# Start of the expert phases: the wait on the second token gather ahead of the early expert weight loads, and the place of the second gather's transposes within phase 0's gate/up products

A Trainium2 kernel in raw Bass, reviewed for correctness before it was run.

## The reference

~~~python
import jax, jax.numpy as jnp
from jax import lax
import numpy as np
D_MODEL = 1024
BATCH = 1
SEQ = 512
DEPTH = 1
DEC_BATCH = 8
DEC_SEQ = 8
PAST_LEN = 4096
PAGE_SIZE = 128
RET_H = 4
RET_DK = 64
RET_DV = 128
DN_H = 4
DN_DK = 128
DN_DV = 128
CONV_W = 4
CHUNK = 64
ROPE_BASE = 10000.0
N_GROUPS = 4
EXPERTS_PER_GROUP = 4
N_EXPERTS = N_GROUPS * EXPERTS_PER_GROUP
TOP_K = 2
D_EXPERT = 256
PLE_DIM = 256
EPS = 1e-6
RET_QK = RET_H * RET_DK
RET_VW = RET_H * RET_DV
DN_QK = DN_H * DN_DK
DN_VW = DN_H * DN_DV
DN_CONV_CH = 2 * DN_QK + DN_VW
IN_WIDTHS = (RET_QK, RET_QK, RET_VW, RET_VW, DN_CONV_CH, DN_VW, DN_H, DN_H, D_MODEL, D_MODEL)
IN_COLS = sum(IN_WIDTHS)
kernel_name = "hybrid_retention_gdn_hmoe_step"
def _split_points():
    pts, acc = [], 0
    for w in IN_WIDTHS[:-1]:
        acc += w
        pts.append(acc)
    return pts
def rmsnorm(x, g):
    xf = x.astype(jnp.float32)
    y = xf * lax.rsqrt(jnp.mean(xf * xf, axis=-1, keepdims=True) + EPS)
    return (y * g.astype(jnp.float32)).astype(x.dtype)
def rms_plain(xf):
    return xf * lax.rsqrt(jnp.mean(xf * xf, axis=-1, keepdims=True) + EPS)
def l2norm(xf):
    return xf * lax.rsqrt(jnp.sum(xf * xf, axis=-1, keepdims=True) + EPS)
def rotary(x, pos):
    half = x.shape[-1] // 2
    inv = 1.0 / (ROPE_BASE ** (jnp.arange(half, dtype=jnp.float32) / half))
    ang = pos.astype(jnp.float32)[:, None] * inv[None, :]
    cos, sin = jnp.cos(ang), jnp.sin(ang)
    x1, x2 = x[..., :half], x[..., half:]
    return jnp.concatenate([x1 * cos - x2 * sin, x1 * sin + x2 * cos], axis=-1)
def chunk_len(L):
    return CHUNK if L % CHUNK == 0 else L
def to_chunks(x, c):
    B, H, L = x.shape[:3]
    x = x.reshape((B, H, L // c, c) + x.shape[3:])
    return jnp.moveaxis(x, 2, 0)
def from_chunks(x):
    x = jnp.moveaxis(x, 0, 2)
    return x.reshape((x.shape[0], x.shape[1], -1) + x.shape[4:])
def retention(q, k, v, log_gamma, s0):
    c = chunk_len(q.shape[2])
    idx = jnp.arange(c, dtype=jnp.float32)
    diff = idx[:, None] - idx[None, :]
    causal = diff >= 0
    lg = log_gamma[:, None, None]
    decay = jnp.where(causal, jnp.exp(jnp.where(causal, diff, 0.0) * lg), 0.0)
    q_dec = jnp.exp((idx + 1.0)[None, :] * log_gamma[:, None])
    k_dec = jnp.exp((c - 1.0 - idx)[None, :] * log_gamma[:, None])
    chunk_dec = jnp.exp(c * log_gamma)
    def step(s, inp):
        qc, kc, vc = inp
        scores = jnp.einsum('bhid,bhjd->bhij', qc, kc) * decay
        o = (jnp.einsum('bhij,bhjv->bhiv', scores, vc)
             + jnp.einsum('bhid,bhdv->bhiv', qc * q_dec[..., None], s))
        s = s * chunk_dec[:, None, None] + jnp.einsum('bhjd,bhjv->bhdv', kc * k_dec[..., None], vc)
        return s, o
    s, o = lax.scan(step, s0, (to_chunks(q, c), to_chunks(k, c), to_chunks(v, c)))
    return from_chunks(o), s
def gated_delta(q, k, v, g, beta, s0):
    c = chunk_len(q.shape[2])
    dv = v.shape[-1]
    incl = jnp.tril(jnp.ones((c, c), dtype=bool))
    strict = jnp.tril(jnp.ones((c, c), dtype=bool), k=-1)
    eye = jnp.eye(c, dtype=jnp.float32)
    def step(s, inp):
        qc, kc, vc, gc, bc = inp
        G = jnp.cumsum(gc, axis=-1)
        diff = G[..., :, None] - G[..., None, :]
        dec = jnp.where(incl, jnp.exp(jnp.where(incl, diff, 0.0)), 0.0)
        kk = jnp.einsum('bhid,bhjd->bhij', kc, kc)
        a_mat = jnp.where(strict, kk * dec * bc[..., :, None], 0.0)
        eG = jnp.exp(G)[..., None]
        rhs = jnp.concatenate([bc[..., None] * vc, bc[..., None] * eG * kc], axis=-1)
        sol = lax.linalg.triangular_solve(eye + a_mat, rhs, left_side=True, lower=True,
                                          unit_diagonal=True)
        u_mat, w_mat = sol[..., :dv], sol[..., dv:]
        delta = u_mat - jnp.einsum('bhid,bhdv->bhiv', w_mat, s)
        qk = jnp.einsum('bhid,bhjd->bhij', qc, kc) * dec
        o = (jnp.einsum('bhid,bhdv->bhiv', qc * eG, s)
             + jnp.einsum('bhij,bhjv->bhiv', qk, delta))
        g_last = G[..., -1:]
        s = (s * jnp.exp(g_last)[..., None]
             + jnp.einsum('bhjd,bhjv->bhdv', kc * jnp.exp(g_last - G)[..., None], delta))
        return s, o
    s, o = lax.scan(step, s0, (to_chunks(q, c), to_chunks(k, c), to_chunks(v, c),
                               to_chunks(g, c), to_chunks(beta, c)))
    return from_chunks(o), s
def hybrid_layer(h, p_l, s_ret, s_dn, s_conv, positions,
                 norm_mix, w_in, conv_w, dn_a_log, dn_dt_bias, dn_norm,
                 w_ret_up, w_dn_up, w_out,
                 norm_ffn, w_router_group, b_router_group, w_router_expert, b_router_expert,
                 w_gate_up, w_down, norm_ple, w_ple_gate, w_ple_proj):
    B, L, _ = h.shape
    dt = h.dtype
    f32 = jnp.float32
    def heads(t, n):
        return t.reshape(B, L, n, -1).transpose(0, 2, 1, 3).astype(f32)
    u = rmsnorm(h, norm_mix)
    proj = jnp.einsum('bld,de->ble', u, w_in)
    rq, rk, rv, rg, dqkv, dz, da, db, gate_a, gate_b = jnp.split(proj, _split_points(), axis=-1)
    q = rotary(heads(rq, RET_H), positions) * (RET_DK ** -0.5)
    k = rotary(heads(rk, RET_H), positions)
    v = heads(rv, RET_H)
    log_gamma = jnp.log(1.0 - 2.0 ** (-5.0 - jnp.arange(RET_H, dtype=f32)))
    o_r, s_ret_new = retention(q, k, v, log_gamma, s_ret.astype(f32))
    o_r = rms_plain(o_r).transpose(0, 2, 1, 3).reshape(B, L, RET_VW)
    o_r = o_r * jax.nn.silu(rg.astype(f32))
    branch_a = jnp.einsum('blv,vd->bld', o_r.astype(dt), w_ret_up)
    xpad = jnp.concatenate([s_conv.astype(dt), dqkv], axis=1)
    conv = xpad[:, 0:L] * conv_w[0]
    for j in range(1, CONV_W):
        conv = conv + xpad[:, j:j + L] * conv_w[j]
    conv = jax.nn.silu(conv.astype(f32))
    conv_new = xpad[:, L:]
    cq, ck, cv = jnp.split(conv, [DN_QK, 2 * DN_QK], axis=-1)
    qd = l2norm(heads(cq, DN_H)) * (DN_DK ** -0.5)
    kd = l2norm(heads(ck, DN_H))
    vd = heads(cv, DN_H)
    g = -jnp.exp(dn_a_log.astype(f32)) * jax.nn.softplus(da.astype(f32) + dn_dt_bias.astype(f32))
    beta = jax.nn.sigmoid(db.astype(f32))
    o_d, s_dn_new = gated_delta(qd, kd, vd, g.transpose(0, 2, 1), beta.transpose(0, 2, 1),
                                s_dn.astype(f32))
    o_d = rms_plain(o_d) * dn_norm.astype(f32)
    o_d = o_d.transpose(0, 2, 1, 3).reshape(B, L, DN_VW) * jax.nn.silu(dz.astype(f32))
    branch_b = jnp.einsum('blv,vd->bld', o_d.astype(dt), w_dn_up)
    merged = jax.nn.sigmoid(gate_a) * branch_a + jax.nn.sigmoid(gate_b) * branch_b
    h = h + jnp.einsum('bld,de->ble', merged, w_out)
    u = rmsnorm(h, norm_ffn)
    grp_logits = (jnp.einsum('bld,dg->blg', u, w_router_group) + b_router_group).astype(f32)
    grp_prob = jax.nn.softmax(grp_logits, axis=-1)
    grp = jnp.argmax(grp_logits, axis=-1)
    p_grp = jnp.take_along_axis(grp_prob, grp[..., None], axis=-1)
    exp_logits = (jnp.einsum('bld,de->ble', u, w_router_expert) + b_router_expert).astype(f32)
    exp_logits = exp_logits.reshape(B, L, N_GROUPS, EXPERTS_PER_GROUP)
    in_grp = jnp.take_along_axis(exp_logits, grp[..., None, None], axis=2)[..., 0, :]
    top_v, top_i = lax.top_k(in_grp, TOP_K)
    w_top = jax.nn.softmax(top_v, axis=-1) * p_grp
    expert_id = grp[..., None] * EXPERTS_PER_GROUP + top_i
    combine = jnp.sum(jax.nn.one_hot(expert_id, N_EXPERTS, dtype=f32) * w_top[..., None], axis=-2)
    combine = combine.astype(dt)
    moe = jnp.zeros_like(h)
    for e in range(N_EXPERTS):
        gu = jnp.einsum('bld,df->blf', u, w_gate_up[e])
        hid = jax.nn.silu(gu[..., :D_EXPERT]) * gu[..., D_EXPERT:]
        moe = moe + combine[..., e:e + 1] * jnp.einsum('blf,fd->bld', hid, w_down[e])
    h = h + moe
    u = rmsnorm(h, norm_ple)
    gate = jax.nn.sigmoid(jnp.einsum('bld,de->ble', u, w_ple_gate))
    h = h + gate * jnp.einsum('blp,pd->bld', p_l, w_ple_proj)
    return h, s_ret_new, s_dn_new, conv_new
def setup_inputs(seed: int = 0) -> dict:
    key = jax.random.key(seed)
    ks = jax.random.split(key, 32)
    f32 = jnp.float32
    def nrm(k, shape, scale):
        return jax.random.normal(k, shape, f32) * scale
    def gain(k, shape):
        return 1.0 + 0.05 * jax.random.normal(k, shape, f32)
    dt_init = jax.random.uniform(ks[11], (DEPTH, DN_H), f32, 0.001, 0.1)
    return {
        "x_prompt": nrm(ks[0], (BATCH, SEQ, D_MODEL), 1.0),
        "x_sample": nrm(ks[1], (DEC_BATCH, DEC_SEQ, D_MODEL), 1.0),
        "p_prompt": nrm(ks[2], (DEPTH, BATCH, SEQ, PLE_DIM), 1.0),
        "p_sample": nrm(ks[3], (DEPTH, DEC_BATCH, DEC_SEQ, PLE_DIM), 1.0),
        "state_ret": nrm(ks[4], (DEPTH, DEC_BATCH, RET_H, RET_DK, RET_DV), 0.5),
        "state_dn": nrm(ks[5], (DEPTH, DEC_BATCH, DN_H, DN_DK, DN_DV), 0.1),
        "state_conv": nrm(ks[6], (DEPTH, DEC_BATCH, CONV_W - 1, DN_CONV_CH), 0.5),
        "norm_mix": gain(ks[7], (DEPTH, D_MODEL)),
        "w_in": nrm(ks[8], (DEPTH, D_MODEL, IN_COLS), D_MODEL ** -0.5),
        "conv_w": nrm(ks[9], (DEPTH, CONV_W, DN_CONV_CH), CONV_W ** -0.5),
        "dn_a_log": jnp.log(jax.random.uniform(ks[10], (DEPTH, DN_H), f32, 1.0, 16.0)),
        "dn_dt_bias": jnp.log(jnp.expm1(dt_init)),
        "dn_norm": gain(ks[12], (DEPTH, DN_DV)),
        "w_ret_up": nrm(ks[13], (DEPTH, RET_VW, D_MODEL), RET_VW ** -0.5),
        "w_dn_up": nrm(ks[14], (DEPTH, DN_VW, D_MODEL), DN_VW ** -0.5),
        "w_out": nrm(ks[15], (DEPTH, D_MODEL, D_MODEL), D_MODEL ** -0.5),
        "norm_ffn": gain(ks[16], (DEPTH, D_MODEL)),
        "w_router_group": nrm(ks[17], (DEPTH, D_MODEL, N_GROUPS), D_MODEL ** -0.5),
        "b_router_group": nrm(ks[18], (DEPTH, N_GROUPS), 0.01),
        "w_router_expert": nrm(ks[19], (DEPTH, D_MODEL, N_EXPERTS), D_MODEL ** -0.5),
        "b_router_expert": nrm(ks[20], (DEPTH, N_EXPERTS), 0.01),
        "w_gate_up": nrm(ks[21], (DEPTH, N_EXPERTS, D_MODEL, 2 * D_EXPERT), D_MODEL ** -0.5),
        "w_down": nrm(ks[22], (DEPTH, N_EXPERTS, D_EXPERT, D_MODEL), D_EXPERT ** -0.5),
        "norm_ple": gain(ks[23], (DEPTH, D_MODEL)),
        "w_ple_gate": nrm(ks[24], (DEPTH, D_MODEL, D_MODEL), D_MODEL ** -0.5),
        "w_ple_proj": nrm(ks[25], (DEPTH, PLE_DIM, D_MODEL), PLE_DIM ** -0.5),
        "norm_final": gain(ks[26], (D_MODEL,)),
    }
def reference(x_prompt, x_sample, p_prompt, p_sample, state_ret, state_dn, state_conv,
              norm_mix, w_in, conv_w, dn_a_log, dn_dt_bias, dn_norm,
              w_ret_up, w_dn_up, w_out,
              norm_ffn, w_router_group, b_router_group, w_router_expert, b_router_expert,
              w_gate_up, w_down, norm_ple, w_ple_gate, w_ple_proj, norm_final):
    f32 = jnp.float32
    bp, lp = x_prompt.shape[0], x_prompt.shape[1]
    ls = x_sample.shape[1]
    pos_prompt = jnp.arange(lp, dtype=jnp.int32)
    pos_sample = PAST_LEN + jnp.arange(ls, dtype=jnp.int32)
    zero_ret = jnp.zeros((bp, RET_H, RET_DK, RET_DV), f32)
    zero_dn = jnp.zeros((bp, DN_H, DN_DK, DN_DV), f32)
    zero_conv = jnp.zeros((bp, CONV_W - 1, DN_CONV_CH), x_prompt.dtype)
    hp, hs = x_prompt, x_sample
    ret_p, dn_p, conv_p, ret_s, dn_s, conv_s = [], [], [], [], [], []
    for i in range(DEPTH):
        weights = (norm_mix[i], w_in[i], conv_w[i], dn_a_log[i], dn_dt_bias[i], dn_norm[i],
                   w_ret_up[i], w_dn_up[i], w_out[i],
                   norm_ffn[i], w_router_group[i], b_router_group[i], w_router_expert[i],
                   b_router_expert[i], w_gate_up[i], w_down[i], norm_ple[i], w_ple_gate[i],
                   w_ple_proj[i])
        hp, r_p, d_p, c_p = hybrid_layer(hp, p_prompt[i], zero_ret, zero_dn, zero_conv,
                                         pos_prompt, *weights)
        hs, r_s, d_s, c_s = hybrid_layer(hs, p_sample[i], state_ret[i], state_dn[i],
                                         state_conv[i], pos_sample, *weights)
        ret_p.append(r_p)
        dn_p.append(d_p)
        conv_p.append(c_p)
        ret_s.append(r_s)
        dn_s.append(d_s)
        conv_s.append(c_s)
    y_prompt = rmsnorm(hp, norm_final)
    y_sample = rmsnorm(hs, norm_final)
    ret_prompt = jnp.stack(ret_p, axis=0)
    dn_prompt = jnp.stack(dn_p, axis=0)
    conv_prompt = jnp.stack(conv_p, axis=0)
    ret_sample = jnp.stack(ret_s, axis=0)
    dn_sample = jnp.stack(dn_s, axis=0)
    conv_sample = jnp.stack(conv_s, axis=0)
    return (y_prompt, y_sample, ret_prompt, dn_prompt, conv_prompt, ret_sample, dn_sample, conv_sample)
_drawn_inputs = setup_inputs
def setup_inputs(seed=0):
    import zlib
    import numpy as np
    out = dict(_drawn_inputs(seed))
    spreads = {}
    factors = {'dn_norm': 2.898, 'b_router_expert': 13.169, 'norm_ple': 6.814, 'b_router_group': 5.124}
    for name, (base, spread) in spreads.items():
        noise = np.random.default_rng([zlib.crc32(name.encode()), seed]).standard_normal(out[name].shape)
        drawn = base * np.exp(spread * noise) if base else spread * noise
        out[name] = __import__('jax').numpy.asarray(drawn.astype(out[name].dtype))
    for name, factor in factors.items():
        out[name] = (out[name] * factor).astype(out[name].dtype)
    return out
~~~

## The kernel before

This version passed the check below.

Parts that the change does not touch are left out, as marked.

~~~python
from contextlib import ExitStack
import numpy as np
import concourse.bass as bass
from concourse import mybir
F32 = mybir.dt.float32
U32 = mybir.dt.uint32
ALU = mybir.AluOpType
ACT = mybir.ActivationFunctionType
AX = mybir.AxisListType
P = 128
D = 1024
KD = D // P
LP, NB, LS = 512, 8, 8
TOK = LP + NB * LS
NT = 5
HALF = TOK // 2
H = 4
RDK, DK, DV = 64, 128, 128
CW = 4
NCONV = 12
NG, NE_G, NEXP, DE = 4, 4, 16, 256
CAP, BS = 96, 32
NPH = NEXP * CAP // P
NOV = 32
SLOTS = NEXP * CAP + NOV * BS
PAST = 4096
EPS = 1e-6
CHUNK_W = 4096
RING = 3
GAMMA = [1.0 - 2.0 ** (-5.0 - h) for h in range(H)]
LEVELS = [2, 4, 8, 16, 32, 64]
LAST = [0, 1, 4, 2, 3]
HEADK = [(0, 1), (1, 2), (2, 4), (4, 6), (6, 8)]
ORDER = [4, 1, 0, 3, 2]
POS = {t: i for i, t in enumerate(ORDER)}
BIG = 3.0e38
NFAST = 8
FAST_BANK = [0, 1, 0, 2, 3, 2, 3]
# ... lines 39 to 51 left out
def constant_tables():
# ... lines 53 to 71 left out
    c["lev1t"] = np.tile(c["lev1"][:64].T, (2, 1))
    c["ident2"] = np.tile(np.eye(64, dtype=f), (2, 1))
# ... lines 74 to 106 left out
CHUNKS = ["qk", "v", "dq", "dk", "dv", "rg", "dz", "ga0", "ga1", "upr", "gb0", "gb1", "upd", "wo0", "wo1"]
# ... lines 108 to 199 left out
PAIR = {"ab", "tmv", "rS", "rO", "rN", "oN", "cv", "rg", "dz", "sUs", "wo"}
FIXED = {"ids", "wh", "wg", "sh", "tk", "pq"}
OWN = {"tmq", "ss", "xr"}
FAST = {"wx", "wy", "ux", "uy"}
KORD = [4, 5, 0, 1, 6, 7, 2, 3]
SINGLE = {"abT", "rt", "rtT", "cnt", "rTq", "rTk", "rO4", "rOt", "rU", "rUs", "gG", "gC", "gs", "gK", "gQ", "gA", "lY", "lX", "lT", "gV", "gk", "gW", "gU",
          "sD", "sDs", "sO", "sO4", "sOt", "sU", "x2a", "x2b", "x2c", "rank", "warm"}
CHUNK_OF = {"tmq": lambda s: 0, "tmv": lambda s: 1, "cv": lambda s: 2 + s[1] // 4, "rg": lambda s: 5, "dz": lambda s: 6,
            "wx": lambda s: (7, 8, 10, 11)[s[1] // 2], "wy": lambda s: (7, 8, 10, 11)[s[1] // 2], "ux": lambda s: (9, 12)[s[1]], "uy": lambda s: (9, 12)[s[1]],
            "wo": lambda s: 13 + s[2]}
ACT_EVAC = {"ss", "tmq", "tmv", "rTk", "rO", "sO", "rO4", "rOt", "sO4", "sOt", "cv", "rN", "oN", "rg", "gG", "gs", "ab", "x2a", "x2b", "rt", "gA", "lY", "gW", "gU", "dz",
            "wx", "ux", "pp"}
DVE_EVAC = {"xr", "abT", "rTq", "rS", "rU", "rUs", "gC", "gK", "gQ", "lX", "lT", "gV", "gk", "sD", "sDs", "sU", "sUs", "wo", "wy", "uy",
# ... lines 213 to 272 left out
def build(nc, a, o):
    plan = Plan()
    CAT, NCONST = const_layout()
    STEPS = plan.steps
    u_rows = nc.dram_tensor("u_rows", (TOK, D), F32, kind="Internal").ap()
    n_rows = nc.dram_tensor("n_rows", (2 * P, TOK), F32, kind="Internal").ap()
    y_slots = nc.dram_tensor("y_slots", (SLOTS, D), F32, kind="Internal").ap()
    with ExitStack() as ctx:
        def sb(name, shape, dt=F32):
            return ctx.enter_context(nc.sbuf_tensor(name, shape, dt))
        sems = {}
        def sem(name):
            if name not in sems:
                sems[name] = ctx.enter_context(nc.semaphore(name))
            return sems[name]
        const = sb("const", [P, NCONST])
        HEAD = 2 * P + 1
# ... lines 290 to 305 left out
        RINGO, UT, OR, CS, SQ, RR, MISC = 0, 12288, 16896, 19200, 26112, 27264, 28416
        BLK = MISC + 612
        MEM = BLK + 36 * 512
# ... lines 309 to 351 left out
        E_ = [(slot(8 + t) if t < 4 else slot(21)) for t in range(NT)]
        AT_ = [(slot(12 + t) if t < 4 else slot(21) + 256) for t in range(NT)]
        X_ = [(slot(16 + t) if t < 4 else slot(22)) for t in range(NT)]
        XT_ = [(slot(23 + t) if t < 4 else slot(31)) for t in range(NT)]
        Y_ = [(slot(27 + t) if t < 4 else slot(31) + 256) for t in range(NT)]
        MSK = [slot(32), slot(33)]
        A = [hb(Am_[t], t) for t in range(NT)]
        D2 = [hb(D2_[t], t) for t in range(NT)]
        E = [hb(E_[t], t, P) for t in range(NT)]
# ... lines 361 to 363 left out
        AD = [packed(AT_[t], t) for t in range(NT)]
        A21 = [view(AT_[t] + 256, H, 64, n=64) for t in range(4)]
        X = [packed(X_[t], t) for t in range(NT)]
        Gr = [hb(X_[t], t, P) for t in range(NT)]
        XT = [hb(XT_[t], t) for t in range(NT)]
        Y = [packed(Y_[t], t) for t in range(NT)]
        XD = [packed(Y_[t] + 256, t) if t < 4 else XT[t] for t in range(NT)]
        masked = [slot(32) + 256 * i for i in range(4)]
        U_ = [(slot(0 + t) if t < 4 else slot(34)) for t in range(NT)]
        U = [view(U_[t], H, DV, n=ntok(t)) for t in range(NT)]
        nwT = [hb(AT_[t], t, P) for t in range(NT)]
        KD_ = [(slot(16 + t) if t < 4 else slot(35)) for t in range(NT)]
# ... lines 376 to 419 left out
        SCR = RINGO + 8192
# ... lines 421 to 452 left out
        pos = sb("pos", [P, NT, 2])
        ov = sb("ov", [P, 4, NEXP])
        ovf = sb("ovf", [P, NOV + 1])
        ovi = sb("ovi", [P, NOV + 1], U32)
        ovu = sb("ovu", [P, 2, NEXP], U32)
        ovs = sb("ovs", [P, 3, 2 * NT])
        posu = sb("posu", [P, NT, 2], U32)
        placeu = sb("placeu", [P, 3, 2 * NT], U32)
        placef = kr[:, 0].rearrange("p t h -> p (t h)").rearrange("p (a b) -> p a b", a=2)
        ids = sb("ids", [P, NPH], U32)
        ids_ov = sb("ids_ov", [P, NOV], U32)
        idx1 = sb("idx1", [P, 1], U32)
        wcomb = sb("wcomb", [P, 2, NT])
        ms = sb("ms", [P, 3, NT])
        WB = [BLK + 6144, BLK, BLK + 12288, RINGO]
        w_gu_flat = [view(b, CHUNK_W) for b in WB]
        w_dn_flat = [view(b + 4096, 2 * D) for b in WB]
        w_gu = [view(b, KD, 2 * DE) for b in WB]
        w_dn = [view(b + 4096, 2, D) for b in WB]
        xg = [view(OR + D * i, D) for i in range(2)]
        xT = [view(SQ + D * i, KD, P) for i in range(2)]
        hid = [view(CS + 5120 + DE * i, DE) for i in range(2)]
        hT = [view(CS + 5632 + DE * i, 2, P) for i in range(2)]
        sgt = [view(CS + 6144 + DE * i, DE) for i in range(2)]
        yb = [view(UT + D * i, D) for i in range(2)]
        w_pg = [view(at, KD, 512) for at in (BLK, BLK + 12288)]
        ga = [[view(BLK + 8192 + 2048 * i + D * j, D) for j in range(2)] for i in range(2)]
        yout = [view(BLK + 4096 + D * i, D) for i in range(2)]
        nfin = view(BLK + 16384, D)
        sgp = [view(SQ + D * i, D) for i in range(2)]
        u3T = view(RINGO, KD, TOK)
        junk = view(CS + 5120, D)
        pair = [ctx.enter_context(nc.psum_tensor(f"pair{i}", [P, 2, 512], F32)) for i in range(2)]
        single = [ctx.enter_context(nc.psum_tensor(f"single{i}", [P, 512], F32)) for i in range(4)]
        sx_bank = [pair[i // 2][:, i % 2, :] for i in (0, 1, 2, 0, 3, 2, 3)]
        idp = [pair[0][:, 1, 0:2 * NEXP], pair[1][:, 1, 0:2 * NOV]]
        q_bank = [pair[t // 2][:, t % 2, :] for t in range(4)] + [single[0]]
        ss_bank = [single[1][:, 0:HALF], single[2][:, 0:HALF]]
        xr_bank = single[3]
        def fast_weights(g):
            w = ring[CHUNK_OF["wy"](("wy", g)) % RING].rearrange("p (k c) -> p k c", k=KD)
            lo, hi = (slice(256 * i + P * (g % 2), 256 * i + P * (g % 2) + P) for i in range(2))
            return [[w[:, 0:4, c], w[:, 4:8, c]] for c in (lo, hi)]
        def up_weights(r, cols):
            w = ring[CHUNK_OF["uy"](("uy", r)) % RING].rearrange("p (k c) -> p k c", k=H)
            return [[w[:, 0:2, c], w[:, 2:4, c]] for c in (cols, slice(512 + cols.start, 512 + cols.stop))]
        def up_rows(r, i, j):
            return (o_ret, o_dn)[r][:, 2 * i:2 * i + 2, HALF * j:HALF * j + HALF]
        def fast_bank(s):
            b = plan.buf[s]
            if s[0] in ("ux", "uy") and s[3] == 1:
                return pair[b // 2][:, b % 2, 0:HALF]
            return single[b][:, 0:HALF]
        def gate_wait(eng, r, m):
            g = 4 * r + 2 * (m // 4) + m % 2
            eng.wait_ge(sem("gate"), 2 * g + (1 if m % 4 >= 2 else 2))
            if m % 4 < 2:
                ev_wait(eng, ("wx", g, 2))
        def fast_rows(i, j):
            return uT[:, 4 * i:4 * i + 4, HALF * j:HALF * j + HALF]
        def fast_out(g):
            m = 4 * (g // 2) + g % 2
            return sg[:, m % 8, :], sg[:, (m + 2) % 8, :]
        def split(ap):
            return ap.rearrange("p (a b) -> p a b", a=2)
        def pair576(s):
            return pair[plan.buf[s]][:, :, 0:HALF]
        def halves(s, n, w):
            return pair[plan.buf[s]][0:n, :, 0:2 * w].rearrange("p c (h w) -> p c h w", h=2)
        def by_half(ap):
            return ap.rearrange("p (h c) w -> p c h w", c=2)
        def heads(s, n, w):
            return single[plan.buf[s]][0:n, 0:H * w].rearrange("p (h w) -> p h w", h=H)
        def tri(t):
            return C("tri") if t < 4 else C("tri_s", 64)
        def bc(ap, n, a_, w):
            return ap.unsqueeze(2).broadcast_to([n, a_, w])
        def bh(ap, n, w):
            return ap.unsqueeze(1).broadcast_to([n, H, w])
        s_mm = sem("mm_done")
        def ev(kind):
            return sem(evac_sem(kind))
        def mm_wait(eng, s):
            eng.wait_ge(s_mm, plan.mm[s])
        def ev_wait(eng, s):
            eng.wait_ge(ev(s[0]), plan.evac[s])
        block = ctx.enter_context(nc.Block())
        @block.sync
        def _(sp):
            for i, (lo, hi) in enumerate(HEADK):
                sp.dma_start(uT[:, lo:hi, :], a["xT"][:, lo:hi, :]).then_inc(sem(f"ld_x{i}"), 16)
                sp.dma_start(ring[0][:, 512 * lo:512 * hi], a["w_qk"][:, 512 * lo:512 * hi]).then_inc(sem(f"ld_qk{i}"), 16)
                if i == 2:
                    sp.dma_start(const[:, 0:HEAD], a["const"][:, 0:HEAD]).then_inc(sem("ld_head"), 16)
            for n, name in enumerate(CHUNKS):
                if n == 0:
                    continue
                if n == 2:
                    sp.dma_start(const[:, HEAD:], a["const"][:, HEAD:]).then_inc(sem("ld_const"), 16)
                if n >= RING:
                    mm_wait(sp, plan.chunk_last[n - RING])
                sp.dma_start(ring[n % RING], a["w_" + name]).then_inc(sem(f"ring{n % RING}"), 16)
                if n == 2:
                    mm_wait(sp, ("ss",))
                    sp.dma_start(sr, a["state_ret"]).then_inc(sem("ld_sr"), 16)
            def load_gu(e):
                sp.dma_start(w_gu_flat[e % 4], a["w_gu"][e * P:(e + 1) * P, :]).then_inc(sem(f"wgu{e % 4}"), 16)
            def load_dn(e):
                sp.dma_start(w_dn_flat[e % 4], a["w_down"][e * P:(e + 1) * P, :]).then_inc(sem(f"wdn{e % 4}"), 16)
            free = {0: ("uy", 1, 1, 1, 6), 1: ("uy", 1, 1, 1, 6), 2: ("wo", ORDER[-1], 1), 3: ("wo", ORDER[-1], 1)}
            free.update({1: ("sx", 1, 5), 2: ("sx", 1, 6), 3: ("sx", 1, 6)})
            for e in range(4):
                mm_wait(sp, free[e])
                if e == 0:
                    sp.wait_ge(sem("mT"), 6)
                    sp.wait_ge(sem("mTv"), 2)
                    sp.wait_ge(sem("sd_stored"), 16)
                if e == 2:
                    load_dn(e)
                    sp.wait_ge(sem("xg0"), 16)
                    sp.wait_ge(sem("xg1"), 16)
                load_gu(e)
                if e != 2:
                    load_dn(e)
                if e == 0:
                    mm_wait(sp, ("sx", 1, 1))
                    sp.dma_start(w_proj.rearrange("p k c -> p (k c)"), a["w_proj"]).then_inc(sem("ld_p"), 16)
                    mm_wait(sp, ("sx", 1, 2))
                    sp.dma_start(pT, a["pT"]).then_inc(sem("ld_p"), 16)
            def store(p):
                sp.wait_ge(sem("y_ready"), 2 * p + 2)
                sp.dma_start(y_slots[p * P:p * P + P, :], yb[p % 2]).then_inc(sem(f"y_stored{p % 2}"), 16)
            def load_ov(e):
                sp.dma_start(w_gu_flat[0], a["w_gu"][bass.ds(e * P, P), :]).then_inc(sem("ov_w"), 16)
                sp.dma_start(w_dn_ov.rearrange("p k c -> p (k c)"), a["w_down"][bass.ds(e * P, P), :]).then_inc(sem("ov_w"), 16)
            for p in range(NPH - 2):
                if p == 4:
                    sp.wait_ge(sem("ov_ready"), 3)
                    n_ov = sp.value_load(ovi[0:1, NOV:NOV + 1], min_val=0, max_val=NOV)
                    e_ov = sp.value_load(ovi[0:1, 0:1], min_val=0, max_val=NEXP - 1)
                sp.wait_ge(sem("gu_mm"), p + 1)
                for e in range(NEXP - 4):
                    if last_phase(e) == p:
                        load_gu(e + 4)
                if p:
                    store(p - 1)
                for e in range(NEXP - 4):
                    if last_phase(e) == p - 1:
                        load_dn(e + 4)
            load_ov(e_ov)
            sp.wait_ge(sem("xT_mm"), NPH)
            sp.dma_start(w_pg[0], a["w_pg0"].rearrange("k p c -> p k c")).then_inc(sem("w_pg"), 16)
            sp.wait_ge(sem("gu_mm"), NPH)
            sp.dma_start(w_pg[1], a["w_pg1"].rearrange("k p c -> p k c")).then_inc(sem("w_pg"), 16)
            with sp.If(n_ov > 1):
                with sp.Fori(1, n_ov) as i:
                    sp.wait_ge(sem("ov_free"), i)
                    load_ov(sp.value_load(ovi[0:1, bass.ds(i, 1)], min_val=0, max_val=NEXP - 1))
            sp.wait_ge(sem("h3"), 1)
            sp.wait_ge(sem("w_pg"), 32)
            sp.dma_start(nfin, a["norm_final"]).then_inc(sem("w_pg"), 16)
            for k, t in enumerate(LAST):
                sp.wait_ge(sem("y_out"), k + 1)
                if k < 4:
                    sp.dma_start(o["y"][t * P:t * P + ntok(t), :], yout[k % 2][0:ntok(t), :]).then_inc(sem(f"out{k % 2}"), 16)
                else:
                    sp.dma_start(o["y"][t * P:t * P + ntok(t), 0:512], yout[k % 2][0:ntok(t), 0:512]).then_inc(sem("out0"), 16)
                    sp.wait_ge(sem("y_half"), 1)
                    sp.dma_start(o["y"][t * P:t * P + ntok(t), 512:D], yout[k % 2][0:ntok(t), 512:D]).then_inc(sem("out0"), 16)
            sp.wait_ge(sem("out0"), 64)
            sp.wait_ge(sem("out1"), 32)
        @block.tensor
        def _(pe):
            def bank_free(s):
                prev = plan.before[s]
                if prev is not None and prev[0] != "warm":
                    ev_wait(pe, prev)
            def chunk(s):
                n = CHUNK_OF[s[0]](s)
                if n:
                    pe.wait_ge(sem(f"ring{n % RING}"), 16 * (n // RING + (n % RING > 0)))
                return ring[n % RING]
            def gemm_channels(s, w, rhs, kk, fresh=True):
                pb = pair[plan.buf[s]]
                for k in range(kk):
                    for hf in range(2):
                        last = nc.tensor.matmul(pb[:, hf, 0:HALF], w(k), rhs[:, k, hf * HALF:(hf + 1) * HALF],
                                                start=(k == 0), stop=(k == kk - 1))
                last.then_inc(s_mm, 1)
            pe.wait_ge(sem("rtmp_ones"), 1)
            for i in range(4):
                nc.tensor.matmul(single[3][:, 0:256], rtmp[:, 0:P], rtmp[:, 0:256], start=True, stop=True)
            for s in STEPS:
                k0 = s[0]
                if s not in plan.mm:
                    continue
                bank_free(s)
                if s == ("rS", 0):
                    pe.wait_ge(sem("ld_const"), 16)
                if s == ("cv", 0):
                    pe.wait_ge(sem("uT"), NT)
                if k0 == "ss":
                    pe.wait_ge(sem("ld_head"), 16)
                    for i in range(KD // 2):
                        pe.wait_ge(sem("xsum"), i + 1)
                        for hf in range(2):
                            last = nc.tensor.matmul(ss_bank[hf], C("ones"), xsq[:, 2 * i, hf * HALF:(hf + 1) * HALF],
                                                    start=(i == 0), stop=(i == KD // 2 - 1))
                    last.then_inc(s_mm, 1)
                elif k0 == "xr":
                    ev_wait(pe, ("ss",))
                    for t in range(NT):
                        last = nc.tensor.transpose(xr_bank[0:ntok(t), 8 * t:8 * t + 8], rr[0][0:8, t * P:t * P + ntok(t)],
                                                   C("ident")[0:8, 0:8])
                    last.then_inc(s_mm, 1)
                elif k0 in ("tk", "tmq"):
                    if k0 == "tk":
                        order = [(s[1], t) for t in range(4)]
                    else:
                        order = [(k, s[1]) for k in range(0 if s[1] == 4 else KD - 1, KD)]
                    k = order[-1][0]
                    pe.wait_ge(sem("xg"), k + 1)
                    pe.wait_ge(sem(f"ld_qk{[k < hi for _, hi in HEADK].index(True)}"), 16)
                    for k, t in order:
                        for rows, cols in sides(t):
                            last = nc.tensor.matmul(q_bank[t][rows, cols], uT[:, k, t * P:t * P + ntok(t)],
                                                    ring[0][:, 512 * k + cols.start:512 * k + cols.stop],
                                                    start=(k == 0), stop=(k == KD - 1))
                    last.then_inc(s_mm, 1)
                elif k0 == "ab":
                    pe.wait_ge(sem("ld_small"), 16 * 3)
                    for k in range(KD):
                        g = 32 * (k % 4)
                        for hf in range(2):
                            last = nc.tensor.matmul(pair[plan.buf[s]][g:g + 32, hf, 0:HALF], w_ab[:, k, :],
                                                    uT[:, k, hf * HALF:(hf + 1) * HALF], start=(k < 4), stop=(k >= 4))
                    last.then_inc(s_mm, 1)
                elif k0 == "abT":
                    ev_wait(pe, ("ab",))
                    for t in range(NT):
                        last = nc.tensor.matmul(single[plan.buf[s]][0:ntok(t), 8 * t:8 * t + 8], abT[:, t * P:t * P + ntok(t)],
# ... lines 694 to 1048 left out
                    t, n = s[1], ntok(s[1])
                    at = 0 if k0 == "x2a" else 4
                    ev_wait(pe, ("wo", t, 0 if k0 == "x2a" else 1))
                    out = single[plan.buf[s]][:, 0:4 * n].rearrange("p (k w) -> p k w", k=4)
                    for k in range(4):
                        last = nc.tensor.transpose(out[:, k, :], h2[0:n, t, (at + k) * P:(at + k + 1) * P], C("ident")[0:n, 0:n])
                    last.then_inc(s_mm, 1)
                elif k0 == "rt":
                    t, n = s[1], ntok(s[1])
                    ev_wait(pe, ("x2a", t))
                    for k in range(KD):
                        if k == 4:
                            ev_wait(pe, second_half(t))
                        g = 32 * (k % 4)
                        last = nc.tensor.matmul(single[plan.buf[s]][g:g + 32, 0:n], w_rt[:, k, :], u2T[POS[t] % 2][:, k, 0:n],
                                                start=(k < 4), stop=(k >= 4))
                    last.then_inc(s_mm, 1)
                elif k0 == "rtT":
                    t, n = s[1], ntok(s[1])
                    ev_wait(pe, ("rt", t))
                    nc.tensor.matmul(single[plan.buf[s]][0:n, 0:20], rtp[POS[t] % 2][:, 0:n], C("pick32"), start=True, stop=True).then_inc(s_mm, 1)
                elif k0 == "rank":
                    t, n = s[1], ntok(s[1])
                    i = POS[t]
                    out = single[plan.buf[s]][0:n, 0:NEXP]
                    if i:
                        pe.wait_ge(sem("cum"), i)
                        nc.tensor.matmul(out, C("ones")[:, 0:n], cum[:, :], start=True, stop=False)
                    pe.wait_ge(sem("picked"), i + 1)
                    nc.tensor.matmul(out, C("before")[0:n, 0:n], esum[0:n, i % 2, :], start=(i == 0), stop=True).then_inc(s_mm, 1)
                elif k0 == "cnt":
                    pe.wait_ge(sem("cum"), NT)
                    nc.tensor.matmul(single[plan.buf[s]][:, 0:NEXP], C("ones"), cum[:, :], start=True, stop=True).then_inc(s_mm, 1)
                elif k0 == "ids":
                    t, n = s[1], ntok(s[1])
                    i = POS[t]
                    pe.wait_ge(sem("pick"), i + 1)
                    if i == 0:
                        ev_wait(pe, ("wo", 2, 0))
                    for j in range(2):
                        last = nc.tensor.matmul(idp[0].rearrange("p (v e) -> p v e", v=2), pick[i % 2][0:n, j, :], eid[0:n, i, j, :, :],
                                                start=(i + j == 0), stop=(i + j == NT))
                    last.then_inc(s_mm, 1)
                elif k0 == "pq":
                    ev_wait(pe, ("wo", ORDER[-1], 1))
                    pe.wait_ge(sem("ld_p"), 32)
                    for hf in range(2):
                        for k in range(2):
                            last = nc.tensor.matmul(pair[hf][:, 0, :], pT[:, k, 0:P], w_proj[:, k, hf * 512:hf * 512 + 512],
                                                    start=(k == 0), stop=(k == 1))
                    last.then_inc(s_mm, 1)
                elif k0 == "warm":
                    nc.tensor.matmul(single[plan.buf[s]][:, 0:s[2]], C("ones"), h2[:, 0, 0:s[2]], start=True, stop=True).then_inc(s_mm, 1)
                else:
                    raise AssertionError(s)
            for key, s in plan.last_use.items():
                if s[0] != "warm":
                    ev_wait(pe, s)
            def overflow_ids():
                pe.wait_ge(sem("eov"), 1)
                for c in range(2 * NT):
                    n = ntok(ORDER[c // 2])
                    last = nc.tensor.matmul(idp[1], pickm[0:n, c, :],
                                            eov[0:n, c].rearrange("p v b -> p (v b)"), start=(c == 0), stop=(c == 2 * NT - 1))
                last.then_inc(sem("ovi_mm"), 1)
            def xpose(p):
                pe.wait_ge(sem(f"xg{p % 2}"), 16 * (p // 2 + 1))
                if p:
                    pe.wait_ge(sem("xT"), p)
                for k in range(KD):
                    out = single[k // 4][:, (k % 4) * P:(k % 4 + 1) * P]
                    last = nc.tensor.transpose(out, xg[p % 2][:, k * P:(k + 1) * P], C("ident"))
                last.then_inc(sem("xT_mm"), 1)
            def down(p):
                pe.wait_ge(sem("hT"), p + 1)
                for e in experts_of(p):
                    pe.wait_ge(sem(f"wdn{e % 4}"), 16 * (e // 4 + 1))
                if p >= 2:
                    pe.wait_ge(sem("y_ready"), 2 * p - 2)
                if p == 1:
                    pe.wait_ge(sem("ov_ready"), 3)
                for n in range(2):
                    for k in range(2):
                        for e, _, g in blocks_of(p):
                            last = nc.tensor.matmul(pair[p % 2][BS * g:BS * g + BS, n, :], hT[p % 2][:, k, BS * g:BS * g + BS],
                                                    w_dn[e % 4][:, k, n * 512:(n + 1) * 512], start=(k == 0), stop=(k == 1))
                last.then_inc(sem("dn_mm"), 1)
            def ov_xpose(i):
                pe.wait_ge(sem("ov_xg"), 16 * i + 16)
                pe.sem_inc(sem("ov_turn"), 1)
                for k in range(KD):
                    last = nc.tensor.transpose(single[0][:, BS * k:BS * k + BS], xg_ov[:, k * P:(k + 1) * P], C("ident")[0:BS, 0:BS])
                last.then_inc(sem("ov_pe"), 1)
            def ov_gu(i):
                pe.wait_ge(sem("ov_dve"), 3 * i + 1)
                pe.wait_ge(sem("ov_w"), 32 * i + 32)
                for k in range(KD):
                    for g in range(4):
                        last = nc.tensor.matmul(single[1][BS * g:BS * g + BS, 0:P], xT_ov[:, k, :], w_gu[0][:, k, P * g:P * g + P],
                                                start=(k == 0), stop=(k == KD - 1))
                last.then_inc(sem("ov_pe"), 1)
            def ov_hT(i):
                pe.wait_ge(sem("ov_dve"), 3 * i + 2)
                pe.sem_inc(sem("ov_turn"), 1)
                nc.tensor.transpose(single[0][:, DE:DE + 64], hid_ov, C("ident")[0:64, 0:64]).then_inc(sem("ov_pe"), 1)
            def ov_down(i):
                pe.wait_ge(sem("ov_dve"), 3 * i + 3)
                for k in range(2):
                    for g in range(4):
                        last = nc.tensor.matmul(single[1][BS * g:BS * g + BS, DE:2 * DE], hT_ov[:, BS * k:BS * k + BS],
                                                w_dn_ov[:, k, DE * g:DE * g + DE], start=(k == 0), stop=(k == 1))
                last.then_inc(sem("ov_pe"), 1)
            xpose(0)
            for p in range(NPH):
                pe.wait_ge(sem("xT" if p else "xT_half"), p + 1)
                for e in experts_of(p):
                    pe.wait_ge(sem(f"wgu{e % 4}"), 16 * (e // 4 + 1))
                if p:
                    pe.wait_ge(sem("hid"), p)
                for k in range(KD):
                    if p == 0 and k == 4:
                        xpose(1)
                    for e, _, g in blocks_of(p):
                        last = nc.tensor.matmul(single[3][BS * g:BS * g + BS, :], xT[p % 2][:, k, BS * g:BS * g + BS],
                                                w_gu[e % 4][:, k, :], start=(k == 0), stop=(k == KD - 1))
                last.then_inc(sem("gu_mm"), 1)
                if 0 < p < NPH - 1:
                    xpose(p + 1)
                if p == 1:
                    overflow_ids()
                if p == NPH - 1:
                    ov_xpose(0)
                if p:
                    down(p - 1)
                pe.wait_ge(sem("hid"), p + 1)
                for k in range(2):
                    last = nc.tensor.transpose(single[2][:, k * P:(k + 1) * P], hid[p % 2][:, k * P:(k + 1) * P], C("ident"))
                last.then_inc(sem("hT_mm"), 1)
            ov_gu(0)
            down(NPH - 1)
            ov_hT(0)
            ov_down(0)
            n_ov = pe.value_load(ovi[0:1, NOV:NOV + 1], min_val=0, max_val=NOV)
            with pe.If(n_ov > 1):
                with pe.Fori(1, n_ov) as i:
                    ov_xpose(i)
                    ov_gu(i)
                    ov_hT(i)
                    ov_down(i)
            def p_product(t):
                n = ntok(t)
                if t == 1:
                    pe.wait_ge(sem("y_ready"), 2 * NPH)
                elif t > 2:
                    pe.wait_ge(sem("pp"), t - 1)
                for hf in range(2):
                    for k in range(2):
                        for rows, cols in sides(t):
                            last = nc.tensor.matmul(pair[t % 2][rows, hf, cols], pT[:, k, t * P:t * P + n],
                                                    w_proj[:, k, hf * 512 + cols.start:hf * 512 + cols.stop], start=(k == 0), stop=(k == 1))
                last.then_inc(sem("pp_mm"), 1)
            for t in range(1, NT - 1):
                p_product(t)
            def u3_transpose(k):
                t, n = LAST[k], ntok(LAST[k])
                pe.wait_ge(sem("h3"), k + 1)
                if k >= 2:
                    pe.wait_ge(sem("u3T"), 2 * k - 2)
                for c in range(KD):
                    out = single[2 * (k % 2) + c // 4][:, (c % 4) * n:(c % 4 + 1) * n]
                    last = nc.tensor.transpose(out, h2[0:n, t, c * P:(c + 1) * P], C("ident")[0:n, 0:n])
                last.then_inc(sem("u3_mm"), 1)
            u3_transpose(0)
            p_product(NT - 1)
            for k, t in enumerate(LAST):
                n = ntok(t)
                pe.wait_ge(sem("u3T"), 2 * k + 2)
                pe.wait_ge(sem("w_pg"), 32)
                if k < 2:
                    pe.wait_ge(sem("pp"), 4 + k)
                for hf in range(2):
                    if k >= 2:
                        pe.wait_ge(sem("sgp"), 2 * k - 3 + hf)
                    for c in range(KD):
                        for rows, cols in sides(t):
                            last = nc.tensor.matmul(pair[(k + 1) % 2][rows, hf, cols], u3T[:, c, t * P:t * P + n], w_pg[hf][:, c, cols],
                                                    start=(c == 0), stop=(c == KD - 1))
                    last.then_inc(sem("pg_mm"), 1)
                    if hf == 0 and k + 1 < NT:
                        u3_transpose(k + 1)
        @block.scalar
        def _(act):
            act.dma_start(vec[:, :], a["vec"]).then_inc(sem("ld_vec"), 16)
            act.dma_start(w_ab[:, :, :], a["w_ab"]).then_inc(sem("ld_small"), 16)
            act.dma_start(w_rt[:, :, :], a["w_rt"]).then_inc(sem("ld_small"), 16)
            act.dma_start(cst, a["state_conv"]).then_inc(sem("ld_small"), 16)
            link_n = [0]
            def link(ins):
                link_n[0] += 1
                ins.then_inc(sem("act_link"), 1)
                act.wait_ge(sem("act_link"), link_n[0])
            copy = lambda out, in_, scale=1.0: nc.scalar.activation(out, in_, ACT.Copy, scale=scale)
            for s in STEPS:
                k0 = s[0]
                if k0 == "ss":
                    for k in range(KD):
                        act.wait_ge(sem(f"ld_x{[k < hi for _, hi in HEADK].index(True)}"), 16)
                        nc.scalar.activation(xsq[:, k, :], uT[:, k, :], ACT.Square).then_inc(sem("xsq"), 1)
                    act.wait_ge(sem("ld_head"), 16)
                    mm_wait(act, s)
                    for hf in range(2):
                        last = nc.scalar.activation(rr[0][:, hf * HALF:(hf + 1) * HALF], ss_bank[hf], ACT.Sqrt, bias=C("eps"), scale=1.0 / D)
                    last.then_inc(ev(k0), 1)
                elif k0 == "x2a":
                    t, n = s[1], ntok(s[1])
                    mm_wait(act, s)
                    copy(u2T[POS[t] % 2][:, 0:4, 0:n], single[plan.buf[s]][:, 0:4 * n].rearrange("p (k w) -> p k w", k=4)).then_inc(ev(k0), 1)
                elif k0 == "sx" and s[2] == 0:
                    mm_wait(act, s)
                    if s[1]:
                        act.wait_ge(sem("sx_pre"), 1)
                        act.wait_ge(sem("sx_part"), 1)
                    else:
                        act.wait_ge(sem("mT"), 6)
                        act.wait_ge(sem("mTv"), 2)
                    copy(wpart[0], sx_bank[0]).then_inc(sem("sx_p0"), 1)
                elif k0 == "sqa":
                    t, n = s[1], ntok(s[1])
                    ev_wait(act, ("wo", t, 0))
                    if POS[t]:
                        act.wait_ge(sem("ms"), POS[t])
                    nc.scalar.activation(sqj[0:n, 0:512], h2[0:n, t, 0:512], ACT.Square, accum_out=rs[0:n, 2, t:t + 1]).then_inc(sem("sqa"), 1)
                elif k0 in ("x2b", "x2c"):
                    t, n = s[1], ntok(s[1])
                    if POS[t] < NT - 1:
                        ev_wait(act, ("wo", t, 1))
                        nc.scalar.activation(sqj[0:n, 512:D], h2[0:n, t, 512:D], ACT.Square, accum_out=ms[0:n, 0, t:t + 1]).then_inc(sem("ms"), 1)
                    if k0 == "x2b":
                        mm_wait(act, s)
                        copy(u2T[POS[t] % 2][:, 4:8, 0:n], single[plan.buf[s]][:, 0:4 * n].rearrange("p (k w) -> p k w", k=4)).then_inc(ev(k0), 1)
                    if POS[t] == NT - 1:
# ... lines 1290 to 1569 left out
        def _(dve):
            V = nc.vector
# ... lines 1572 to 2246 left out
        def _(pool):
            G = nc.gpsimd
# ... lines 2249 to 2442 left out
def kernel(x_prompt, x_sample, p_prompt, p_sample, state_ret, state_dn, state_conv, norm_mix, w_in, conv_w, dn_a_log,
# ... lines 2444 to 2447 left out
    A_ = np.asarray
# ... lines 2449 to 2486 left out
    ins = {k: nc.dram_tensor("in_" + k, v_.shape, mybir.dt.from_np(v_.dtype), kind="ExternalInput").ap() for k, v_ in a.items()}
    shapes = {"y": (TOK, D), "ret_prompt": (P, 2, DV), "ret_sample": (P, NB, 2, DV), "dn_prompt": (DK, H, DV),
              "dn_sample": (DK, NB, H, DV), "conv": (P, NCONV, 27)}
    outs = {k: nc.dram_tensor("out_" + k, sh, F32, kind="ExternalOutput").ap() for k, sh in shapes.items()}
# ... lines 2491 to 2501 left out
~~~

## The change

The change takes the second token gather off the critical path at the start of the expert phases. The sync queue now waits only for the first gather before it loads expert 2's gate/up weights, and waits for the second gather before expert 3's. On the tensor engine, the transposes of the second gathered tile move from the middle of phase 0's gate/up contraction to its last quarter. A later second gather therefore stalls the tensor engine less.

~~~diff
--- before.py
+++ after.py
@@ -569,8 +569,9 @@
                     sp.wait_ge(sem("sd_stored"), 16)
                 if e == 2:
                     load_dn(e)
                     sp.wait_ge(sem("xg0"), 16)
+                if e == 3:
                     sp.wait_ge(sem("xg1"), 16)
                 load_gu(e)
                 if e != 2:
                     load_dn(e)
@@ -1165,9 +1166,9 @@
                     pe.wait_ge(sem(f"wgu{e % 4}"), 16 * (e // 4 + 1))
                 if p:
                     pe.wait_ge(sem("hid"), p)
                 for k in range(KD):
-                    if p == 0 and k == 4:
+                    if p == 0 and k == 6:
                         xpose(1)
                     for e, _, g in blocks_of(p):
                         last = nc.tensor.matmul(single[3][BS * g:BS * g + BS, :], xT[p % 2][:, k, BS * g:BS * g + BS],
                                                 w_gu[e % 4][:, k, :], start=(k == 0), stop=(k == KD - 1))
~~~

## The check

The check is the build for the chip, then a run in the instruction-level simulator with its race detector on. The run must end, and the outputs must be finite and agree with the reference within bounds. The ways it can end:

A. it passes
B. a data race: two accesses to the same memory (SBUF, PSUM or DRAM) that nothing orders, a PSUM bank conflict among them
C. a semaphore race: a wait that different increments can meet, or an increment or clear that is not ordered with a wait and can change what the wait sees
D. deadlock or hang: instructions wait on each other for ever, whether the build finds the cycle, the simulator stops, or the run times out
E. NaN or inf turns up in an output or on the way
F. wrong values: finite, but they differ from the reference by more than the check allows
G. a read of memory that was never written or still holds another tile's data, or an access out of bounds
H. the build refuses the kernel: no space, an operand or instruction that the hardware rules do not allow, or a check of the builder such as low-precision accumulation
I. the chip stops the program with an error

## The review, before the run

**Phase 0, `xT[0]` (least trust).** `xpose(0)` transposes eight 128-column blocks: k 0..3 into `single[0]` and k 4..7 into `single[1]`. Another engine copies them into `xT[0]`.

The gate/up loop then opens with `pe.wait_ge(sem("xT" if p else "xT_half"), p + 1)`. For p = 0 this is only `xT_half >= 1`. The name and the two-bank layout say that k 0..3 are evacuated at that point. Every later phase waits for the full `xT >= p + 1`.

The second half of `xT[0]` therefore needs its own guard before the k = 4 product. The visible loop has no wait of its own there. The only one is inside `xpose(1)`: `if p: pe.wait_ge(sem("xT"), p)`, which is `xT >= 1`. With the call at `k == 4`, that wait stood exactly before the first read of `xT[0][:, 4, ...]`. It served both the reuse of `single[0]`/`single[1]` and this read.

With the call at `k == 6`, the order on the tensor engine is:
- wait `xT_half >= 1`, then the waits on `wgu0` and `wgu1`;
- products k = 0..3, which are covered;
- products k = 4 and 5, which read columns 4 and 5 of `xT[0]` with no wait on the second copy;
- `xpose(1)`, which waits `xT >= 1`;
- products k = 6 and 7, which are covered.

With four 32-row blocks per k, eight matmuls read unguarded data. The weight semaphores cannot stand in, because they count DMAs that do not depend on the evacuation. The `hid` wait is skipped at p = 0.

In time the copy would probably win: sixteen fp32 matmuls of 512 columns come before k = 4, against one 512-column copy. The values may well be right. A race detector works on ordering, however, and nothing orders that write with these reads. The evacuation code is not shown. The change would be safe only if `xT_half` covered at least k 0..5, which does not fit two banks of four blocks.

**Sync queue, `w_gu_flat[2]`.** It covers BLK+12288 to BLK+16384. The old code waited for `xg0` and `xg1` before writing it; now only `xg0 >= 16` does, besides `mm_wait(sp, free[2])` on `("sx", 1, 6)`. `xg` lies at OR..OR+2048, so the gather's destination does not overlap. A lost transitive order could matter only if hidden code touches those slots between the two gathers. `load_dn(2)` into the tail of the same block already ran before both waits. This is a smaller suspicion, and it would also be a data race.

**`w_gu_flat[3]`.** It covers RINGO to RINGO+4096. It still follows both gathers, since `xg0` was waited at e = 2 and `xg1` at e = 3. Safe.

**Semaphore counts.** `xg1 >= 16` is met by the first odd gather alone, as before. `xT_mm` still gets one increment from `xpose(1)` and `gu_mm` one from phase 0, in the same order. `wgu2` and `wgu3` each get 16 from one load. Safe.

**PSUM.** Phase 0 accumulates in `single[3]`; `xpose(1)` writes `single[0]` and `single[1]`. Interleaving at k = 6 does not touch the open group. The banks are rewritten only after `xT >= 1`. Safe.

**`xg[1]` and `xT[1]`.** `xpose(1)` still waits `xg1 >= 16`, and phase 1 waits `xT >= 2`. Safe.

**Deadlock.** Phase 0 needs experts 0 and 1, loaded before either gather wait. Gather 1 feeds `xpose(1)`, and nothing shown makes that gather depend on products k = 4 or 5. The `xT` increment for phase 0 depends only on `xpose(0)`. No cycle is visible.

**Shapes, dtypes, build rules, numerics.** No operand changes. Going by the names alone: The `SQ` memory under `xT[0]` held `xsq` earlier, so a premature read would more likely meet stale data than unwritten bytes.

Chances: A 10%, B 83%, C 1%, D 1%, E 0.5%, F 2%, G 2%, H 0.3%, I 0.2%.

Forecast: B

## The result

The version failed with a data race.

~~~text
RaceCondition: Single-core race (core 0)
READ(mem) without proper synchronization with prior op WRITE(mem) which is DVE instruction #717, but this READ is only synchronized with DVE instructions through #716.
Prior Instruction I-6435 : DVE TensorTensor out=[dt.float32@mem_set+26624:[[47460, 128], [1, 512]]] in=[dt.float32@single1_set:[[512, 128], [1, 512]], dt.float32@vec_set+12:[[101, 128], [1, 4], [0, 128]]] op=AluOpType.mult  update:S[xT]++1
Current Instruction I-3023 :  PE Matmult out=[dt.float32@single3_set:[[512, 32], [1, 512]]] in=[dt.float32@mem_set+37220:[[47460, 128], [1, 512]], dt.float32@mem_set+26624:[[47460, 128], [1, 32]]] start_tensor_calc=False stop_tensor_calc=False tile_size=(128, 32) tile_position=(0, 0) 
~~~

## The repair

A later version passed the same check. Against the failing version:

~~~diff
--- before.py
+++ after.py
@@ -1161,18 +1161,20 @@
                 last.then_inc(sem("ov_pe"), 1)
             xpose(0)
             for p in range(NPH):
                 pe.wait_ge(sem("xT" if p else "xT_half"), p + 1)
                 for e in experts_of(p):
                     pe.wait_ge(sem(f"wgu{e % 4}"), 16 * (e // 4 + 1))
                 if p:
                     pe.wait_ge(sem("hid"), p)
                 for k in range(KD):
+                    if p == 0 and k == 4:
+                        pe.wait_ge(sem("xT"), 1)
                     if p == 0 and k == 6:
                         xpose(1)
                     for e, _, g in blocks_of(p):
                         last = nc.tensor.matmul(single[3][BS * g:BS * g + BS, :], xT[p % 2][:, k, BS * g:BS * g + BS],
                                                 w_gu[e % 4][:, k, :], start=(k == 0), stop=(k == KD - 1))
                 last.then_inc(sem("gu_mm"), 1)
                 if 0 < p < NPH - 1:
                     xpose(p + 1)
                 if p == 1:
~~~

## Why

**The addresses name the access.** `RINGO, UT, OR, CS, SQ, RR, MISC = 0, 12288, 16896, 19200, 26112, 27264, 28416` puts `xT[0]` at 26112. Each k takes 128 columns, so k = 4 starts at 26112 + 4·128 = 26624. That is both the output address of the DVE write and the stationary address of the matmul.

The matmul's other operand is at 37220. `BLK = MISC + 612` is 29028, and `WB[0]` is `BLK + 6144` = 35172. Row k = 4 of `w_gu[0]` is at 35172 + 4·512 = 37220. With 32 stationary columns and `tile_position=(0, 0)`, the reader is block g = 0 of k = 4 in phase 0, one of the four products right after k = 3.

**The missing order.** The write takes 512 columns from `single1`, scales them and raises `xT`: `update:S[xT]++1`. It evacuates the second four blocks of `xpose(0)`. Phase 0 enters its loop through `pe.wait_ge(sem("xT" if p else "xT_half"), p + 1)`, so it has waited only for `xT_half`.

Before the change, `if p == 0 and k == 4:` called `xpose(1)`. Its `if p: pe.wait_ge(sem("xT"), p)` is `xT >= 1`. That wait guarded the reuse of `single[0]` and `single[1]`, and, by its place, also the k = 4 read.

With `k == 6`, the tensor engine meets that wait only after the products for k = 4 and 5. Four blocks for each k make eight matmuls that read `xT[0]` with nothing ordering them after the write. The detector reports one of the eight. PE is synchronized with DVE "through #716", and the write is #717. The message calls the write the "prior op", so in the simulated run it came first. What was missing was the order.

That DVE #716 is the evacuation that raises `xT_half` fits the numbers, but the evacuation lines are left out and the message does not say so.

**The repair.** It adds `pe.wait_ge(sem("xT"), 1)` under `if p == 0 and k == 4:`. The increment sits on the DVE write itself, so a tensor engine past this wait reads finished data. That is a cure, not a silencing: the edge the detector asked for now exists ahead of all eight reads.

`xpose(1)` stays at `k == 6`. Its own `xT` wait is then already met for p = 1, and what can still stall it is `xg1`.

**What has nothing to do with it.** The sync-queue part of the change, with `xg0` before expert 2's load and `xg1` before expert 3's, is not touched by the repair, and the repaired version passed. Moving `xpose(1)` to `k == 6` is also sound in itself. The fault was that the wait for k = 4 moved along with the call.

**Not settled.** The runs show neither how close the two accesses were in time nor whether the failing version's outputs were right.

## On a chip

Yes, it could do harm: if the DVE write were late, the products for k = 4 and 5 would use old bytes of `xT[0]` and phase 0 would give wrong numbers without an error. This rests on the code and on the Trainium skill's "Trainium Architecture — The Big Picture", which says that engines run in parallel and synchronize only through semaphores. Whether the write would in fact be late on a chip is not shown.

## The review in hindsight

The review was right, both in the letter and in the cause. The deciding step was to ask what else the wait inside the moved call had been guarding: "It served both the reuse of `single[0]`/`single[1]` and this read." It then listed the tensor engine's order with the call at k = 6 and found k = 4 and 5 without a wait. The tool named one of exactly those eight matmuls.

Two side remarks are weaker. "In time the copy would probably win: sixteen fp32 matmuls of 512 columns" treats the products as one after another. The four blocks write different 32-partition groups, and the Trainium skill's "TensorE: Matmul & The Clock Gate" says that such column tiles run concurrently, so the margin is narrower than that count suggests.

"The `SQ` memory under `xT[0]` held `xsq` earlier" rests on no printed line and is wrong: `xsq` does not lie at `SQ`. The forecast of B does not rest on either remark.

The smaller suspicion about `w_gu_flat[2]` was kept below the main one. The passing repair leaves that order as changed, so the detector found no race there.

## What to carry to other kernels

When a call moves within a loop, list every wait inside it and ask which later instructions of that engine relied on the wait's old place, including ones outside the call. A loop entered on a "half ready" semaphore needs the "fully ready" wait ahead of the first read of the second half, better written at that read than borrowed from a helper. Work being probably finished in time gives no order; between two engines the order has to come from a semaphore.
